# A change to a kernel

A Trainium2 kernel in raw Bass. Each change is traced through the code before it is run; then its result is given, and at the end why.

## The inputs

From the reference program:

~~~python
D_MODEL = 1024
BATCH = 1
SEQ = 256
DEPTH = 1
GRID_W = 64
CTX_LEN = 256
HEAD_DIM = 64
N_Q_HEADS = 8
N_KV_HEADS = 2
Q_GROUP = N_Q_HEADS // N_KV_HEADS
ATT_Q_W = N_Q_HEADS * HEAD_DIM
ATT_KV_W = N_KV_HEADS * HEAD_DIM
Q_BLOCK = 128
ROPE_THETA = 10000.0
ROPE_AXIS_DIM = HEAD_DIM // 2
HY_W = D_MODEL // 4
HY_ORDER = 2
HY_SHORT = 3
HY_BANDS = 16
HY_EMB = 2 * HY_BANDS + 1
HY_FFN = 64
HY_DECAY_TARGET = 1e-2
HY_DECAY_SHORT_PCT = 0.3
HY_DECAY_LONG_PCT = 1.5
FN_GROUPS = 4
FN_GROUP_W = D_MODEL // 16
FN_W = FN_GROUPS * FN_GROUP_W
MIX_W = ATT_Q_W + HY_W + FN_W
N_BRANCH = 3
OFF_Q = 0
OFF_K = OFF_Q + ATT_Q_W
OFF_V = OFF_K + ATT_KV_W
OFF_HY = OFF_V + ATT_KV_W
OFF_FN = OFF_HY + (HY_ORDER + 1) * HY_W
OFF_GATE = OFF_FN + FN_W
IN_W = OFF_GATE + N_BRANCH * D_MODEL
N_EXPERTS = 16
EXPERT_FF = 2 * D_MODEL
CAPACITY_FACTOR = 2
EPS = 1e-6
DEPTH_2 = 2
RWKV_WIDTH = D_MODEL // 4
RWKV_HEADS = RWKV_WIDTH // HEAD_DIM
RWKV_DECAY_LORA = 64
RWKV_ICLR_LORA = 64
MLA_V = 64
def setup_inputs(seed=0):
    out = dict(first_inputs(seed))
    for name, value in second_inputs(seed + 1).items():
        if name != "x":
            out[name + "_2"] = value
    return out
def setup_inputs(seed=0):
    import zlib
    import numpy as np
    out = dict(_drawn_inputs(seed))
    spreads = {}
    factors = {'ctx': 3.986,
     'norm1_g': 5.975,
     'norm2_g': 6.934,
     'q_gain': 8.0,
     'k_gain': 8.0,
     'hy_short_b': 7.852,
     'hy_f_b1': 6.227,
     'hy_f_b2': 5.088,
     'hy_f_freq': 8.0,
     'rwkv_w_up_2': 8.0,
     'rwkv_a_up_2': 3.103,
     'rwkv_k_k_2': 5.522,
     'rwkv_k_a_2': 5.595,
     'rwkv_ln_g_2': 8.0,
     'rwkv_ln_b_2': 8.0,
     'mla_q_norm_g_2': 8.0,
     'mla_kv_norm_g_2': 8.0,
     'ret_gn_g_2': 7.663}
    for name, (base, spread) in spreads.items():
        noise = np.random.default_rng([zlib.crc32(name.encode()), seed]).standard_normal(out[name].shape)
        drawn = base * np.exp(spread * noise) if base else spread * noise
        out[name] = jnp.asarray(drawn.astype(out[name].dtype))
    for name, factor in factors.items():
        out[name] = (out[name] * factor).astype(out[name].dtype)
    return out
~~~

## The kernel

This version passes the check below. Parts that the changes do not touch are left out, as marked.

~~~python
from contextlib import ExitStack
import numpy as np
import concourse.bass as bass
from concourse import mybir
P = 128
D = 1024
KD = D // P
T = 256
NT = T // P
HEAD = 64
E = 16
CAP = 2 * T // E
# ... lines 13 to 28 left out
MUL, ADD, SUB, MAX = ALU.mult, ALU.add, ALU.subtract, ALU.max
def shape_tables():
# ... lines 31 to 107 left out
    out["tri"] = np.stack([s_ < t_, s_ > t_, s_ <= t_, s_ > t_], 1)
# ... lines 109 to 111 left out
    out["slots"] = np.broadcast_to(np.arange(1, CAP + 1), (P, CAP))
# ... lines 113 to 115 left out
PACKS = dict(
    mixer_consts=dict(tri=(4, P), level_fwd=(8, P), level_bwd=(8, P), ahead=(NT, T), behind=(NT, T),
# ... lines 118 to 123 left out
    at, out = 0, {}
# ... lines 125 to 162 left out
    at, out = 0, {}
# ... lines 164 to 167 left out
def host_layout(i):
    def pad(a):
        return np.concatenate([a, np.zeros((P - a.shape[0],) + a.shape[1:], a.dtype)], 0)
    rows = lambda a: a.reshape(-1, P, a.shape[-1]).transpose(1, 0, 2).reshape(P, -1)
# ... lines 172 to 188 left out
    o["small1"] = np.concatenate([pad(i["hy_f_w1"][0]), pad(i["hy_f_w2"][0]), pad(i["hy_f_w3"][0]),
                                  rows(i["w_router"][0])], 1)
    o["positions"] = np.broadcast_to(i["positions_2"].reshape(1, T), (P, T))
# ... lines 192 to 199 left out
    tiles = np.concatenate([wi[..., :kpe], wi[..., kpe + 32:], wi[..., kpe:kpe + 32], gap,
                            np.zeros(wi.shape[:2] + (P,), wi.dtype)], 2).reshape(*wi.shape[:2], 24, P)
    o["w_in_2"] = panels(tiles[:, :, [j for pair in IN_PAIRS for j in pair]].reshape(*wi.shape[:2], -1), 16)
    o["w_out_2"] = panels(i["w_out_2"], 16)
    o["vec2"] = np.stack([np.concatenate([
# ... lines 205 to 208 left out
        np.broadcast_to(i["ret_log_rate_2"][l].reshape(1, 8), (P, 8))], 1) for l in range(2)])
    o["small2"] = np.stack([np.concatenate([
        i["rwkv_w_up_2"][l].reshape(P, 256), i["rwkv_a_up_2"][l].reshape(P, 256), i["rwkv_g_up_2"][l],
        rows(i["mla_w_uq_2"][l]), rows(i["mla_w_ukv_2"][l])], 1) for l in range(2)])
# ... lines 213 to 236 left out
class Arena:
    def __init__(self, ring, cols):
        self.ring, self.at, self.cols = ring, 0, cols
    def take(self, *dims, rows=P):
# ... lines 241 to 243 left out
        a = self.ring[0:rows, self.at:self.at + n]
# ... lines 245 to 257 left out
def attention(nc, c, ps, ar, q_of, k_of, v_of, out_of, n_heads, n_keys):
    kt = n_keys // P
    with Stage(nc, "attention") as st:
# ... lines 261 to 265 left out
        scored, lowest, exped, inverted, scaled, turned, copied, mixed, stored = (st.sem(n) for n in (
            "scored", "lowest", "exped", "inverted", "scaled", "turned", "copied", "mixed", "stored"))
        units = [(h, t) for h in range(n_heads) for t in range(NT)]
        with st.block() as block:
            @block.tensor
            def _(pe):
                def scores(u):
                    h, t = units[u]
                    if u >= 4:
                        pe.wait_ge(exped, u - 3)
                    pe.matmul(ps[u % 4][:, 0:n_keys], q_of(h, t), k_of(h), start=True, stop=True).then_inc(scored, 1)
                def turn(u):
                    pe.wait_ge(scaled, u + 1)
                    if u >= 2:
                        pe.wait_ge(copied, u - 1)
# ... lines 281 to 284 left out
                def mix(h):
                    pe.wait_ge(copied, 2 * h + 2)
                    if h >= 2:
                        pe.wait_ge(stored, h - 1)
# ... lines 289 to 301 left out
            def _(ve):
                def head(u):
                    ve.wait_ge(scored, u + 1)
                    if u >= 4:
                        ve.wait_ge(exped, u - 3)
                    ve.tensor_reduce(low[:, u % 4:u % 4 + 1], ps[u % 4][:, 0:n_keys], AX.X, MAX,
                                     negate=True).then_inc(lowest, 1)
                def tail(u):
                    ve.wait_ge(exped, u + 1)
# ... lines 311 to 320 left out
            def _(sc):
                def turn_out(u):
# ... lines 323 to 326 left out
                    sc.activation(probT[:, h % 2, :, t * P:(t + 1) * P],
                                  ps[4 + u % 2][:, 0:n_keys].rearrange("p (j n) -> p j n", n=P),
                                  ACT.Copy).then_inc(copied, 1)
                def store(h):
                    sc.wait_ge(mixed, h + 1)
                    o = out_of(h)
                    sc.activation(o[1], ps[6 + h % 2][o[0]:o[0] + HEAD, 0:T], ACT.Copy).then_inc(stored, 1)
                for u in range(len(units) + 6):
                    if u < len(units):
# ... lines 336 to 338 left out
                        sc.activation(prob[:, u % 4], ps[u % 4][:, 0:n_keys], ACT.Exp, bias=low[:, u % 4:u % 4 + 1],
                                      accum_out=tot[:, u % 4:u % 4 + 1]).then_inc(exped, 1)
# ... lines 341 to 355 left out
class LongConv:
    def __init__(self, sems, c, ps, bufs, cst, spec, n, z, bias, gate, out):
        self.c, self.ps, self.cst, self.n, self.z, self.bias, self.gate, self.out = c, ps, cst, n, z, bias, gate, out
        self.turned, self.copied, self.transformed, self.products, self.mixed, self.inverse, self.gated = sems
# ... lines 360 to 367 left out
    def pe_transform(self, pe):
        pe.wait_ge(self.copied, self.n + 1)
# ... lines 370 to 382 left out
    def dve_copy(self, ve):
        ve.wait_ge(self.turned, self.n + 1)
        ve.tensor_copy(self.zt, self.ps[0].rearrange("p (a b) -> p a b", b=T)).then_inc(self.copied, 1)
    def dve_mix(self, ve):
        f1, f2, s, bank = self.f1, self.f2, self.spec, lambda f: self.ps[1 + f][:, 0:T]
# ... lines 388 to 406 left out
        self.cst, self.positions, self.tables = cst, positions, tables
# ... lines 408 to 435 left out
def project_in(nc, c, ps, ring, extra, I, cst, tables, xT, hT, vec, cond, mod, gain, proj, kv, spare, in_slots, in_loaded,
               consts_here):
    with Stage(nc, "project_in") as st:
# ... lines 439 to 446 left out
        rows = st.sb("rows", [P, 2 * P])
# ... lines 448 to 452 left out
        slots, turns, first, tiles = 6, 3, 2, 4
# ... lines 454 to 456 left out
        with st.block() as block:
# ... lines 458 to 473 left out
            def _(pe):
# ... lines 475 to 482 left out
                def turn(n):
# ... lines 484 to 486 left out
                    for j in range(2):
                        mm = pe.transpose(ps[7][:, j * P:(j + 1) * P], rows[:, j * P:(j + 1) * P], c["ident"])
# ... lines 489 to 511 left out
            def _(sc):
# ... lines 513 to 515 left out
                def tile_rows(n):
# ... lines 517 to 519 left out
                    sc.activation(rows, ps[5][:, 0:2 * P], ACT.Copy).then_inc(rows_out, 1)
# ... lines 521 to 562 left out
def project_out(nc, c, ps, I, ring, extra, early, late, xT, h, mod, gain, proj, mix, router, expert_slots, expert_loaded,
                final_g, t, cond, kv, spec, ctx_h):
    with Stage(nc, "project_out") as st:
# ... lines 566 to 576 left out
        rows = st.sb("rows", [P, 2 * P])
# ... lines 578 to 584 left out
        with st.block() as block:
            @block.sync
            def _(sp):
                for slot, src, sem in late:
                    sp.dma_start(slot, src).then_inc(sem, 16)
# ... lines 590 to 609 left out
            def _(pe):
# ... lines 611 to 618 left out
                def turn(n):
# ... lines 620 to 622 left out
                    for j in range(2):
                        mm = pe.transpose(ps[7][:, j * P:(j + 1) * P], rows[:, j * P:(j + 1) * P], c["ident"])
# ... lines 625 to 650 left out
            def _(sc):
                for q in range(KD):
                    d.act_added(sc, q, 0, 0)
                    if q in sum_behind:
# ... lines 655 to 657 left out
                        sc.activation(rows, ps[5][:, 0:2 * P], ACT.Copy).then_inc(rows_out, 1)
# ... lines 659 to 704 left out
def prepare_heads(nc, c, ps, ar, cst, vec, q, kv, k_other, v_tok):
# ... lines 706 to 710 left out
    with Stage(nc, "heads") as st:
# ... lines 712 to 714 left out
        with st.block() as block:
# ... lines 716 to 743 left out
            def _(ve):
# ... lines 745 to 750 left out
                for g, w in enumerate((1, 2, 2)):
                    tiles = lambda a: a[:, 0:w * T].rearrange("p (a b) -> p a b", b=T)
                    wide = lambda a: a.unsqueeze(1).broadcast_to([P, w, T])
# ... lines 754 to 760 left out
def hyena_fourier(nc, c, ps, ar, cst, vec, spec, x, fx, hy_out, fn_out, early):
# ... lines 762 to 765 left out
    with Stage(nc, "hyena") as st:
        sems = [st.sem(n) for n in ("turned", "copied", "transformed", "products", "mixed", "inverse", "gated")]
# ... lines 768 to 773 left out
        with st.block() as block:
            @block.sync
            def _(sp):
                for slot, src, sem in early:
                    sp.dma_start(slot, src).then_inc(sem, 16)
# ... lines 779 to 849 left out
def moe(nc, c, ps, cst, hT, place_of, x_sel, slot, slot_loaded, src, xT, gate, pool, w_ff, ff_here, x_gain):
# ... lines 851 to 853 left out
    with Stage(nc, "moe") as st:
# ... lines 855 to 874 left out
        highest, exped, shared, turned, chain, placed, placed_t, numbers_here = (
            st.sem(k) for k in ("highest", "exped", "shared", "turned", "chain", "placed", "placed_t", "numbers_here"))
# ... lines 877 to 886 left out
        with st.block() as block:
            @block.sync
            def _(sp):
                sp.dma_start(numbers, cst["slots"]).then_inc(numbers_here, 16)
                for u in range(6, slots):
                    sp.dma_start(slot[u], src[0, u]).then_inc(slot_loaded[u], 16)
                for r in range(slots, 2 * n):
                    sp.wait_ge(panel_done, r - slots + 1)
                    sp.dma_start(slot[r % slots], src[r // n, r % n]).then_inc(slot_loaded[r % slots], 16)
                sp.dma_start(ff_slot(pool, 0), w_ff[0]).then_inc(ff_here[0], 16)
                with sp.Fori(1, E // 2) as i:
                    for r in range(2 * n):
                        sp.wait_ge(panel_done, i * 2 * n + (r + 1 - slots))
                        sp.dma_start(slot[r % slots], src[i * 2 + r // n, r % n]).then_inc(slot_loaded[r % slots], 16)
# ... lines 901 to 1016 left out
            def _(sc):
# ... lines 1018 to 1030 left out
                for t in range(NT):
                    sc.wait_ge(highest, NT)
                    sc.activation(e1[:, t], ps[t][:, 0:E], ACT.Exp, bias=top[:, t:t + 1],
                                  accum_out=tot[:, t:t + 1]).then_inc(exped, 1)
# ... lines 1035 to 1042 left out
                for t in range(NT):
                    sc.wait_ge(weighted, t + 1)
                    sc.activation(w_tok[:, t, :, 1:4], w_tok[:, t, :, 0:1].broadcast_to([P, E, 3, CAP]), ACT.Copy)\
# ... lines 1046 to 1058 left out
            def _(ve):
# ... lines 1060 to 1080 left out
                ve.wait_ge(exped, NT)
# ... lines 1082 to 1097 left out
                for lo, hi in ((0, head), (head, E)):
                    for t in range(NT):
                        ve.tensor_tensor(sel[:, t, lo:hi], placeT[:, t, lo:hi].unsqueeze(2).broadcast_to([P, hi - lo, CAP]),
                                         numbers.unsqueeze(1).broadcast_to([P, hi - lo, CAP]), ALU.is_equal)\
                            .then_inc(chosen, 1)
                ve.wait_ge(h_turned, 4)
                for t in range(NT):
                    ve.wait_ge(chosen, NT + t + 1)
                    ve.tensor_tensor(w_tok[:, t, :, 0], sel[:, t], aff[:, t].unsqueeze(2).broadcast_to([P, E, CAP]),
# ... lines 1107 to 1132 left out
class Dense:
    def __init__(self, st, c, ring, ps, xT, hT, name, buffers=None, loaded=None, before=0):
        self.c, self.ps, self.xT, self.hT = c, ps, xT, hT
        self.before = before
# ... lines 1137 to 1163 left out
    def act_root(self, sc, m, sums=KD):
        sc.wait_ge(self.summed, sums * (m + 1))
        _, _, bank = self.norm(m)
# ... lines 1167 to 1170 left out
    def act_square_folded(self, sc, m, k):
        if k >= 4:
            sc.wait_ge(self.folded, 6 * m + max(1, k - 4))
        elif m:
# ... lines 1175 to 1182 left out
        _, _, bank = self.norm(m)
# ... lines 1184 to 1190 left out
        _, out, _ = self.norm(m)
# ... lines 1192 to 1195 left out
    def act_norm(self, sc, m, shift, sums=KD):
# ... lines 1197 to 1203 left out
        x, out, _ = self.norm(m)
# ... lines 1205 to 1210 left out
    def dve_lead_shift(self, ve, shift):
        ve.tensor_copy(self.lead[:, :, T:T + 1], shift[:, 0:KD].unsqueeze(2)).then_inc(self.led, 1)
    def dve_lead(self, ve, q, gain):
        ve.tensor_scalar(self.lead[:, q, 0:T], self.xT[:, q], gain[:, q:q + 1], None, MUL).then_inc(self.led, 1)
    def pe_lead(self, pe, w, m, sums, order=range(8)):
# ... lines 1216 to 1224 left out
    def dve_lead_out(self, ve, outs, col):
        for j in range(2):
            bank = self.ps[(0, 7)[j]]
            ve.tensor_copy(col[:, j:j + 1], bank[:, T:T + 1])
            ve.tensor_tensor(outs[j], bank[:, 0:T], self.rstd, MUL).then_inc(self.lead_scaled, 1)
    def pe_lead_pair(self, pe, m, sums, order=range(8)):
# ... lines 1231 to 1233 left out
    def act_lead_gate(self, sc, col):
        sc.wait_ge(self.lead_scaled, 1)
        sc.activation(self.silu[:, 0], self.silu[:, 0], ACT.Silu, bias=col[:, 0:1]).then_inc(self.silu_done, 1)
    def dve_lead_gate(self, ve, hid, col):
        ve.wait_ge(self.panel_done, 1)
        self.dve_lead_out(ve, (self.silu[:, 0], hid[:, 0]), col)
        ve.wait_ge(self.lead_scaled, 2)
        ve.wait_ge(self.silu_done, 1)
        ve.scalar_tensor_tensor(hid[:, 0], hid[:, 0], col[:, 1:2], self.silu[:, 0], ADD, MUL).then_inc(self.bank_free, 1)
# ... lines 1243 to 1282 left out
    def dve_add(self, ve, q, n, gain, norm, m, lead_gain=None):
# ... lines 1284 to 1289 left out
        elif q >= 2:
# ... lines 1291 to 1296 left out
class LayerIn:
    def __init__(self, st, c, l, ring, buffers, ff_here, ps, xT, hT, cond, vec, small, mod, gain, proj, mix, consts, cst,
# ... lines 1299 to 1309 left out
        rows = st.sb("rows", [P, 3, 2 * P])
        acc = consts[:, 0:3 * D].rearrange("p (t n) -> p t n", t=3)
        at = SLOTS * BLK * P
# ... lines 1313 to 1346 left out
        gate_made, gate_out, v_turned, v_copied, halves, exped, q_ready = (
            st.sem(n) for n in ("gate_made", "gate_out", "v_turned", "v_copied", "halves", "exped", "q_ready"))
# ... lines 1349 to 1384 left out
        def turn(pe, n):
# ... lines 1386 to 1388 left out
            for j in range(2):
                mm = pe.transpose(ps[7][:, j * P:(j + 1) * P], rows[:, n % 3, j * P:(j + 1) * P], c["ident"])
# ... lines 1391 to 1505 left out
        def tile_rows(sc, n):
# ... lines 1507 to 1509 left out
            sc.activation(rows[:, n % 3], ps[5][:, 0:2 * P], ACT.Copy).then_inc(rows_out, 1)
        def scalar(sc, beside_last):
# ... lines 1512 to 1575 left out
            for u in range(4):
                for n in range(NT):
                    col = slice(n * P, (n + 1) * P)
                    plus, minus = hb[:, u, n, 0:1], hb[:, u, n, 1:2]
                    sc.activation(b["e1"][:, u, col], cx[:, u, col], ACT.Exp, bias=plus, scale=-rate)
                    sc.activation(b["e2"][:, u, col], cs[:, u, col], ACT.Exp, bias=minus, scale=rate)
                    if u < 2:
                        sc.activation(b["e3"][:, u, col], cs[:, u, col], ACT.Exp, bias=plus, scale=-rate)
            sc.activation(b["ehalf"], hb[:, :, :, 1], ACT.Exp).then_inc(exped, 1)
# ... lines 1585 to 1630 left out
        def vector(ve):
# ... lines 1632 to 1707 left out
            for u in range(4):
                for n in range(NT):
                    col = slice(n * P, (n + 1) * P)
                    m = ve.tensor_tensor_scan(cs[:, u, col], b["sw"][:, u, col], c["zeros"], 0.0, ADD, ADD)
# ... lines 1712 to 1733 left out
            ve.wait_ge(exped, 1)
# ... lines 1735 to 1750 left out
            ve.tensor_copy(b["k"][HEAD:96], ps[7][HEAD:96, 0:T].unsqueeze(1).broadcast_to([32, 8, T]))
            wide = lambda x: x.unsqueeze(1).broadcast_to([96, 2, T])
# ... lines 1753 to 1770 left out
class LayerOut:
    def __init__(self, st, c, l, ring, buffers, ff_here, ps, xT, hT, mod, gain, mix, hid, out_slots, w_ff, after, lead):
# ... lines 1773 to 1775 left out
        col = st.sb("out_col", [P, 2])
# ... lines 1777 to 1820 left out
        def scalar(sc):
# ... lines 1822 to 1827 left out
            d.act_lead_gate(sc, col)
# ... lines 1829 to 1837 left out
        def vector(ve):
# ... lines 1839 to 1846 left out
            d.dve_lead_gate(ve, hid, col)
# ... lines 1848 to 1869 left out
class Store:
    def __init__(self, st, c, ring, buffers, ps, xT, hT, gain, rows, out):
        d = self.d = Dense(st, c, ring, ps, xT, hT, "store", buffers, [])
        gained, turned, by_act, by_dve, stored = (st.sem(n) for n in ("gained", "turned", "by_act", "by_dve", "stored"))
        outs = out.rearrange("(t p) (h d) -> p t h d", p=P, h=2)
        root, rstd = d.root[:, 0:NT], d.root[:, 2:2 + NT]
        bank = lambda t, h: ps[(0, 1, 2, 7)[2 * h + t]]
# ... lines 1877 to 1883 left out
        def sums(pe):
            pe.wait_ge(d.folded, 6)
            pe.wait_ge(d.squared, KD)
            for t in range(NT):
                col = slice(t * P, (t + 1) * P)
                pe.matmul(ps[6][:, t:t + 1], d.rstd[:, col], c["ones"][:, 0:1], start=True, stop=False)
                mm = pe.matmul(ps[6][:, t:t + 1], d.sq[:, 3, col], c["ones"][:, 0:1], start=False, stop=True)
# ... lines 1891 to 1894 left out
        def scalar(sc):
# ... lines 1896 to 1899 left out
            for t in range(NT):
                sc.activation(rows[:, t, 0], bank(t, 0), ACT.Identity, scale=rstd[:, t:t + 1]).then_inc(by_act, 1)
        def vector(ve):
# ... lines 1903 to 1905 left out
            for t in range(NT):
                ve.tensor_scalar(rows[:, t, 1], bank(t, 1), rstd[:, t:t + 1], None, MUL).then_inc(by_dve, 1)
        def sync(sp):
            for t in range(NT):
                sp.wait_ge(by_act, t + 1)
                sp.dma_start(outs[:, t, 0], rows[:, t, 0]).then_inc(stored, 16)
                sp.wait_ge(by_dve, t + 1)
                sp.dma_start(outs[:, t, 1], rows[:, t, 1]).then_inc(stored, 16)
            sp.wait_ge(stored, 64)
        self.sync, self.tensor, self.scalar, self.vector = sync, tensor, scalar, vector
        self.dve_chunk, self.turn = dve_chunk, turn
class Spectrum:
    def __init__(self, st, c, ps, cst, src, vec, spec):
        self.c, self.ps, self.cst, self.src, self.vec, self.spec = c, ps, cst, src, vec, spec
# ... lines 1920 to 1923 left out
        self.masked = st.sb("masked", [P, P])
# ... lines 1925 to 1937 left out
    def sync_first(self, sp):
        sp.dma_start(self.small, self.src).then_inc(self.first_here, 16)
        sp.dma_start(self.feats, self.cst["hy_feats"]).then_inc(self.first_here, 16)
    def sync_later(self, sp):
        for dst, name in ((self.window, "hy_window"), (self.masked, "ones_but_first"), (self.dft, "dft_filter")):
            sp.dma_start(dst, self.cst[name]).then_inc(self.later_here, 16)
# ... lines 1944 to 1958 left out
    def pe_sizes(self, pe):
        pe.wait_ge(self.sized, 1)
        pe.wait_ge(self.later_here, 48)
        for j in range(4):
            mm = pe.matmul(self.ps[0], self.masked if j == 2 else self.c["ones"], self.size[:, j % 2, j // 2],
# ... lines 1964 to 1987 left out
    def dve_window(self, ve):
        ve.wait_ge(self.later_here, 48)
        for t in range(NT):
            for j in range(2):
                ve.wait_ge(self.filtered, 2 * t + j + 1)
                ve.tensor_tensor(self.filt[:, t, j].rearrange("p (o c) -> p o c", o=2),
                                 self.ps[2 + 2 * t + j].rearrange("p (o c) -> p o c", o=2),
                                 self.window[:, t].unsqueeze(1).broadcast_to([P, 2, T]), MUL)\
# ... lines 1996 to 2004 left out
def front(nc, c, ps, ring, extra, I, cst, vec, cond, xT, ctxT, hT, mod, gain, spec, slots, loaded, consts, consts_here):
    v = lambda k: vec[:, V1[k][0]:V1[k][1]]
    n_panels, per_tile, width, tiles = 8, KD // 2, 2 * P, 2
    rows = hT.rearrange("p k n -> p (k n)").rearrange("p (g t d) -> p g t d", g=2, t=NT)
    streams = ((xT, hT[:, :, 0:T]), (ctxT, hT[:, :, T:2 * T]))
    with Stage(nc, "front") as st:
        spectrum = Spectrum(st, c, ps, cst, I["small1"][:, 0:SM1["router"][0]], vec, spec)
        sums = st.sb("sums", [P, width])
# ... lines 2013 to 2016 left out
        ident_here, turned_x, copied, panel_done, sums_out, turned, added = (
            st.sem(k) for k in ("ident_here", "turned_x", "copied", "panel_done", "sums_out", "turned", "added"))
# ... lines 2019 to 2024 left out
        with st.block() as block:
            @block.sync
            def _(sp):
                sp.dma_start(c["ident"], cst["ident"]).then_inc(ident_here, 16)
                for g, src in enumerate((I["x"], I["ctx"])):
                    for t in range(NT):
                        sp.dma_start(rows[:, g, t], src[t * P:(t + 1) * P, :]).then_inc(row_here[2 * g + t], 16)
# ... lines 2032 to 2046 left out
            def _(pe):
# ... lines 2048 to 2067 left out
                for n, (g, t, h) in enumerate(jobs):
                    pe.wait_ge(row_here[2 * g + t], 16)
                    if n >= 4:
                        pe.wait_ge(copied, n - 3)
                    for k in range(4):
                        f = (4 * h + k) * P
                        mm = pe.transpose(ps[2 + n % 4][:, k * P:(k + 1) * P], rows[:, g, t, f:f + P], c["ident"])
# ... lines 2075 to 2097 left out
            def _(sc):
# ... lines 2099 to 2103 left out
                def squares(g):
                    for k in range(KD):
                        sc.wait_ge(copied, 4 * g + 4)
# ... lines 2107 to 2130 left out
            def _(ve):
# ... lines 2132 to 2139 left out
                for n, (g, t, h) in enumerate(jobs):
                    ve.wait_ge(turned_x, n + 1)
                    ve.tensor_copy((xT, ctxT)[g][:, 4 * h:4 * h + 4, t * P:(t + 1) * P],
                                   ps[2 + n % 4].rearrange("p (k n) -> p k n", n=P)).then_inc(copied, 1)
# ... lines 2144 to 2168 left out
    ring = pool[:, KD * 2 * T:KD * 2 * T + RING_COLS]
# ... lines 2170 to 2197 left out
            more = s2.sb("more", [P, 4 * D])
# ... lines 2199 to 2205 left out
class Mixers:
    def __init__(self, st, c, l, ring, ps, cst, proj, tables, vec, xT, gate, mix, b, mark, slots, loaded, w_out, enter):
        sem = lambda k: st.sem(f"m{l}_{k}")
        scored, lowest, exped, inverted, scaled, turned, copied, mixed, stored = (sem(n) for n in (
            "scored", "lowest", "exped", "inverted", "scaled", "turned", "copied", "mixed", "stored"))
        swapped, by_sin, by_cos, tok_turned, tok_out = (sem(n) for n in (
            "swapped", "by_sin", "by_cos", "tok_turned", "tok_out"))
        made, masked, first_off, xt_ready, offs = (sem(n) for n in ("made", "masked", "first_off", "xt_ready", "offs"))
# ... lines 2214 to 2225 left out
        rows_of = lambda half: slice(half * HEAD, (half + 1) * HEAD)
# ... lines 2227 to 2230 left out
        prob = ring[:, mark:mark + 4 * T].rearrange("p (a b) -> p a b", b=T)
        probT = ring[:, mark + 4 * T:mark + 8 * T].rearrange("p (a b c) -> p a b c", a=2, b=NT)
        tok = ring[:, 0:8 * P].rearrange("p (a b c) -> p a b c", a=2, b=2)
        abT, akT, t1 = four(8 * P), four(24 * P), four(40 * P)
        bkT, bbT, xt = four(mark), four(mark + 16 * P), four(mark + 32 * P)
        turned_x = t1.rearrange("p a b c -> p (a b c)").rearrange("p (a b) -> p a b", b=T)[:, 0:4]
        score = t1.rearrange("p a b c -> p a (b c)").rearrange("p a (t n) -> p a t n", t=NT)
        ret_values = ring[:, mark + 48 * P:mark + 52 * P].rearrange("p (t n) -> p t n", t=NT)
        decay = [ring[:, at:at + 2 * T].rearrange("p (t n) -> p t n", t=NT)
                 for at in (28 * T, 30 * T, mark + 26 * T, mark + 28 * T)]
        off = four(MIXED_AT + 9 * T)
        rhs, neg_p = (ring[:, MIXED_AT + (21 + 4 * m) * T:MIXED_AT + (25 + 4 * m) * T]
                      .rearrange("p (a b c) -> p a b c", a=4, b=4) for m in range(2))
        x_inv = four((SLOTS + 1) * BLK * P)
        n_sq, n_root = (ring[:, at:at + 4 * T].rearrange("p (m a b) -> p m a b", m=2, a=2) for at in (2 * T, 6 * T))
        ret_x, gates, ret_y, bonus, y_gain = (proj[:, a:e] for a, e in ((14, 18), (20, 22), (9, 11), (11, 13), (22, 24)))
# ... lines 2247 to 2252 stand in the diff
        score_bank = lambda u: ps[(0, 3, 1, 2)[u % 4]]
        turn_bank = lambda u: ps[4 + u % 2]
# ... lines 2255 to 2261 stand in the diff
        halves = lambda g: (low_rows, high_rows) if g // 2 == 0 else (high_rows, low_rows)
        levels = (cst["level_fwd"], cst["level_bwd"])
        mask = lambda g, n: levels[g // 2][:, n].unsqueeze(1).broadcast_to([P, 4, P])
        part = lambda i, j: ps[i][:, j * P:(j + 1) * P]
        quad = lambda i: ps[i].rearrange("p (a b) -> p a b", b=P)
        order = [(0, 0), (1, 1), (0, 1), (1, 0)]
        head = lambda half, pair: slice((2 * pair + half) * HEAD, (2 * pair + half + 1) * HEAD)
        read_bank = lambda n, half: ps[((0, 2), (1, 5))[n][half]]
        early_bank = lambda q: ps[(6, 5)[q % 2]]
        mean_bank, sum_bank = (ps[0], ps[4]), (ps[1], ps[3])
        normed = (y, ret_y)
        def sync(sp):
# ... lines 2274 to 2277 left out
        def scores(pe, u):
# ... lines 2279 to 2281 left out
            if u >= 4:
                pe.wait_ge(exped, u - 3)
# ... lines 2284 to 2294 left out
        def tensor(pe):
            def turn(u):
                pe.wait_ge(scaled, u + 1)
                if u >= 2:
                    pe.wait_ge(copied, u - 1)
# ... lines 2300 to 2302 left out
            def values(h):
                pe.wait_ge(copied, 2 * h + 2)
                if h >= 2:
                    pe.wait_ge(stored, h - 1)
# ... lines 2307 to 2317 left out
            for u in range(n_units + 5):
# ... lines 2319 to 2323 left out
                    turn(u - 3)
                if u == n_units:
                    pe.wait_ge(exped, 13)
                    turn_tok(1, ps[0])
                if u == n_units + 1:
                    pe.wait_ge(exped, 14)
                    for j in range(4):
                        mm = pe.transpose(ps[3][:, j * P:(j + 1) * P], proj[:, 18 + j % 2, j // 2 * P:(j // 2 + 1) * P],
                                          c["ident"])
                    mm.then_inc(tok_turned, 1)
                if u == n_units + 3:
                    pe.wait_ge(exped, 16)
                    turn_tok(0, ps[2])
# ... lines 2337 to 2354 stand in the diff
                    pe.wait_ge(tok_out, 3)
                else:
                    pe.wait_ge(updated, n - 3)
                if n >= 2:
                    pe.wait_ge(x_made, n - 1)
                for j in range(4):
                    mm = pe.transpose(part(2 + n % 2, j), xt[:, n % 4, j], c["ident"])
                mm.then_inc(x_turned, 1)
            def first(n):
                if n < steps - 4:
                    pe.wait_ge(offs, n + 1)
                pe.wait_ge(x_made, n + 1)
# ... lines 2367 to 2373 stand in the diff
                        mm = pe.matmul(part(n % 2, j), off[:, n % 4, j], x_inv[:, n % 4, j], start=True, stop=True)
                    else:
                        mm = pe.matmul(part(n % 2, j)[q, p], abT[p, n % 4, j, q], x_inv[p, n % 4, j, p], start=True,
                                       stop=True)
                mm.then_inc(t1_made, 1)
            def second(n):
                pe.wait_ge(t1_copied, n + 1)
# ... lines 2381 to 2387 stand in the diff
                        mm = pe.matmul(part(4 + n % 2, j), t1[:, n % 4, j], xt[:, n % 4, j], start=True, stop=True)
                    else:
                        mm = pe.matmul(part(4 + n % 2, j)[p, q], t1[q, n % 4, j, p], xt[q, n % 4, j, q], start=True,
                                       stop=True)
                mm.then_inc(product_made, 1)
            def early_out(q):
                w = slots[q // 2].rearrange("p (b n) -> p b n", n=P)
                if q % 2 == 0:
                    pe.wait_ge(loaded[q // 2], 16 * l + 16)
                if q >= 2:
                    pe.wait_ge(out_added, q - 1)
                elif q == 1:
                    pe.wait_ge(updated, steps)
                else:
                    pe.wait_ge(masked, n_products)
# ... lines 2403 to 2405 left out
            def tell(s, from_state):
                d, n = order[s]
                for half in range(2):
                    if s and not from_state:
                        pe.wait_ge(rhs_out, 2 * (s - 1) + half + 1)
                    elif not s:
                        pe.wait_ge(t1_copied, steps - 1 + half)
                    for pair in range(2):
                        o = ps[half][:, pair * HEAD:(pair + 1) * HEAD]
                        if from_state:
                            mm = pe.matmul(o, kh[rows_of(half), 2 * d + pair, n * P:(n + 1) * P],
                                           state[rows_of(half), d, pair], start=False, stop=True, skip_group_check=True)
                        else:
                            mm = pe.matmul(o, akT[:, 2 * d + n, 2 * half + pair], v_tok[:, n, head(half, pair)],
                                           start=pair == 0, stop=s < 2, skip_group_check=True)
# ... lines 2421 to 2434 left out
            def carry(s):
                d, n = order[s]
                pe.wait_ge(negated, s + 1)
                for half in range(2):
                    for pair in range(2):
                        ch = slice(pair * P + half * HEAD, pair * P + half * HEAD + HEAD)
                        o = ps[3 + d][rows_of(half), pair * HEAD:(pair + 1) * HEAD]
                        pe.matmul(o, tok[:, 0, d, ch], v_tok[:, n, head(half, pair)], start=True, stop=False)
                        mm = pe.matmul(o, tok[:, 1, d, ch], neg_p[:, 2 * d + n, 2 * half + pair], start=False, stop=True)
                mm.then_inc(carried, 1)
            def ret_score(h):
                rows = rows_of(h % 2)
# ... lines 2447 to 2451 left out
                for t in range(NT):
                    mm = pe.matmul(ps[7][:, t * T:(t + 1) * T], proj[rows, 16 + h // 2, t * P:(t + 1) * P],
                                   proj[rows, 14 + h // 2], start=True, stop=True)
                mm.then_inc(ret_scored, 1)
            def ret_values_of(h):
                pe.wait_ge(weighted, h + 1)
                for t in range(NT):
                    mm = pe.matmul(ps[3 + h // 2][rows_of(h % 2), T:2 * T], ret_values[:, t, h * HEAD:(h + 1) * HEAD],
                                   score[:, h, t], start=t == 0, stop=t == NT - 1)
                mm.then_inc(ret_mixed, 1)
            def read_chunks(n):
                for half in range(2):
                    for pair in range(2):
                        o = read_bank(n, half)[rows_of(half), pair * P:(pair + 1) * P]
                        for d in range(2):
                            g, j = 2 * d + n, 2 * half + pair
                            pe.matmul(o, v_tok[:, n, head(half, pair)], bkT[:, g, j], start=pair == d == 0, stop=False,
                                      skip_group_check=True)
                            pe.matmul(o, neg_p[:, g, j], bbT[:, g, j], start=False, stop=False, skip_group_check=True)
            def read_states(n):
                for half in range(2):
                    for pair in range(2):
                        o = read_bank(n, half)[rows_of(half), pair * P:(pair + 1) * P]
                        mm = pe.matmul(o, state[rows_of(half), 1 - n, pair],
                                       rh[rows_of(half), 2 * (1 - n) + pair, n * P:(n + 1) * P], start=False, stop=True,
# ... lines 2477 to 2492 left out
            for n in range(steps + 1):
# ... lines 2494 to 2499 left out
                if n == 4:
                    pe.wait_ge(multiplied, 2)
                    pe.wait_ge(masked, n_products)
# ... lines 2503 to 2549 left out
        def exponent(sc, u):
# ... lines 2551 to 2553 left out
            sc.activation(prob[:, u % 4], score_bank(u)[:, 0:T], ACT.Exp, bias=low[:, u % 4:u % 4 + 1],
                          accum_out=tot[:, u % 4:u % 4 + 1]).then_inc(exped, 1)
# ... lines 2556 to 2558 left out
        def scalar(sc):
            def turn_out(u):
# ... lines 2561 to 2564 left out
                sc.activation(probT[:, h % 2, :, t * P:(t + 1) * P],
                              turn_bank(u)[:, 0:T].rearrange("p (j n) -> p j n", n=P), ACT.Copy).then_inc(copied, 1)
            def store(h):
                sc.wait_ge(mixed, h + 1)
                sc.activation(mix[head_rows(h), 2 + h // 2], mix_bank(h)[head_rows(h), 0:T], ACT.Copy).then_inc(stored, 1)
            for u in range(n_units + 6):
# ... lines 2571 to 2576 left out
                if u == n_units + 2:
                    sc.wait_ge(tok_turned, 1)
                    sc.activation(tok[:, 1], ps[0].rearrange("p (a b) -> p a b", b=2 * P), ACT.Copy).then_inc(tok_out, 1)
                if u == n_units + 3:
                    sc.wait_ge(tok_turned, 2)
                    sc.activation(ret_values.rearrange("p t (k n) -> p (t k) n", n=P), quad(3), ACT.Copy)\
                        .then_inc(tok_out, 1)
                if u == n_units + 4:
                    sc.wait_ge(tok_turned, 3)
                    sc.activation(tok[:, 0], ps[2].rearrange("p (a b) -> p a b", b=2 * P), ACT.Copy).then_inc(tok_out, 1)
# ... lines 2587 to 2630 left out
        def vector(ve):
            link = Chain(ve, chain)
            def lowest_of(u):
                ve.wait_ge(scored, u + 1)
                if u >= 4:
                    ve.wait_ge(exped, u - 3)
                ve.tensor_reduce(low[:, u % 4:u % 4 + 1], score_bank(u)[:, 0:T], AX.X, MAX, negate=True)\
                    .then_inc(lowest, 1)
            def scale(u):
                ve.wait_ge(exped, u + 1)
# ... lines 2641 to 2643 left out
            def rotate(n):
                j = n % 2
                x, to = ret_x[:, 2 * j:2 * j + 2], turned_x[:, 2 * j:2 * j + 2]
                wide = lambda a: a.unsqueeze(1).broadcast_to([P, 2, T])
                if n < 2:
                    ve.wait_ge(swapped, 2)
                    ve.tensor_tensor(to, ps[6 + j].rearrange("p (a b) -> p a b", b=T), wide(tables[:, 0, 1]), MUL)\
                        .then_inc(by_sin, 1)
                elif n < 4:
                    ve.tensor_tensor(x, x, wide(tables[:, 0, 0]), MUL).then_inc(by_cos, 1)
                else:
                    ve.wait_ge(by_cos, j + 1)
                    ve.wait_ge(by_sin, 2)
                    ve.tensor_tensor(x, x, to, ADD).then_inc(by_cos, 1)
            for u in range(n_units + 1):
                if u < n_units:
                    lowest_of(u)
                if u >= 1:
                    scale(u - 1)
# ... lines 2663 to 2676 stand in the diff
                    for j in range(2):
                        ve.scalar_tensor_tensor(bonus[:, j], r[:, j], v("r_k", j), k[:, j], MUL, MUL).then_inc(multiplied, 1)
                if n == 2:
                    ve.wait_ge(rated, 1)
                    ve.tensor_scalar(lg, lg, -1.0, None, MUL).then_inc(signed, 1)
                    ve.wait_ge(signed, 1)
                    ve.wait_ge(opened, 1)
                    for j in range(2):
                        ve.tensor_scalar(gates[:, j], gates[:, j], v("gn_g", j), None, MUL)
                if n == 6:
                    ve.wait_ge(bonus_summed, 1)
                    ve.tensor_tensor(bonus, ps[7].rearrange("p (a b) -> p a b", b=T), vv, MUL).then_inc(bonus_out, 1)
                if n == 7:
# ... lines 2690 to 2710 left out
            for s, (d, n) in enumerate(order):
# ... lines 2712 to 2721 left out
                if s < 2:
                    ve.wait_ge(carried, s + 1)
                    for pair in range(2):
                        u = 2 * d + pair
                        ve.tensor_scalar(state[:, d, pair], ps[3 + d][:, pair * HEAD:(pair + 1) * HEAD],
# ... lines 2727 to 2736 left out
                ve.wait_ge(read, n + 1)
                ve.tensor_copy(y[0:HEAD, :, n * P:(n + 1) * P],
                               read_bank(n, 0)[0:HEAD, 0:2 * P].rearrange("p (a b) -> p a b", b=P)).then_inc(y_by_dve, 1)
            ve.wait_ge(rooted, 1)
            link(ve.reciprocal(flat(n_root[:, 1]), flat(n_root[:, 1])))
            ve.tensor_tensor(ret_mix_rows, ret_y, n_root[:, 1], MUL).then_inc(ret_done, 1)
            centre(0, 2)
            ve.wait_ge(squared, 2)
            link(ve.tensor_tensor(y, y, y_gain, MUL))
            ve.wait_ge(rooted, 2)
            link(ve.reciprocal(flat(n_root[:, 0]), flat(n_root[:, 0])))
            link(ve.tensor_tensor(y, y, n_root[:, 0], MUL))
            ve.tensor_tensor(rwkv_mix, y, bonus, ADD)
# ... lines 2750 to 2756 stand in the diff
                pool.tensor_tensor(xt[:, g], c["ident"].unsqueeze(1).broadcast_to([P, 4, P]), xt[:, g], SUB)\
                    .then_inc(xt_ready, 1)
        self.sync, self.tensor, self.scalar, self.vector, self.gpsimd = sync, tensor, scalar, vector, gpsimd
        self.tensor_beside, self.scalar_beside = tensor_beside, scalar_beside
def mixer_buffers(tr, ring, mix):
    at, b = MIXED_AT, {}
    tiles = lambda first, n: ring[:, first:first + n * T].rearrange("p (a b) -> p a b", b=T)
    for name, n in dict(zs=9, sw=4, a=4, kh=4, kt=4, bt=4, rh=4).items():
        b[name] = tiles(at, n)
        at += n * T
    mark = at
    for name, n in dict(kk=2, sq=2, root=2, cs=4, cx=4, kmod=4).items():
        b[name] = tiles(at, n)
# ... lines 2770 to 2780 left out
    return b, mark
def dense_buffers(st):
    return [st.sb(k, [P, n, T]) for k, n in (("sq", 4), ("root", 1), ("rstd", 1), ("silu", 3))]
def second_block(nc, c, ps, pool, I, cst, vec1, cond, xT, tables, t, ff_here, out):
# ... lines 2785 to 2787 left out
    ring = pool[:, KD * T:]
    small = ring[:, MIX_COLS:]
    with Stage(nc, "trunk") as tr:
# ... lines 2791 to 2798 left out
        b, mark = mixer_buffers(tr, ring, mix)
# ... lines 2800 to 2808 left out
        def mixers(st, l, enter):
            return Mixers(st, c, l, ring, ps, cs, proj, tables, vec, xT, mod[:, 40:48], mix, b, mark, w_out_slots, w_out_here,
# ... lines 2811 to 2929 left out
~~~

## The check

Each version is built for the chip and then run in the instruction-level simulator with its race detector on. The run must end, and the outputs must be finite and agree with the reference within bounds. A version can fail by a data race, a semaphore race, a deadlock, NaN or inf, wrong values, a read of memory that it has not written, or a refusal by the build. The simulator fills memory that was never written with NaN and refuses most reads of bytes that still belong to an earlier tile. The race detector takes semaphore waits and drains, with what follows from them, as order. Queue order serves between TensorE's matmuls and transposes, except in the row-tile case below; on another engine it does not order a compute instruction's write after an earlier compute instruction's read, whatever the distance. It also counts as data races, when nothing orders them, two engines on one PSUM bank and 32-partition quadrant, reads included; two matmuls from different row tiles of one tiling mode into one bank and quadrant; and two Pool instructions in which different Q7 cores both read or both write the same 16 partitions, the cores being counted from each operand's start partition. A wait on an engine's compute instruction covers its earlier compute instructions. Most reads of SBUF or PSUM bytes last written under another tensor's name are refused, padding included.

## Change 1, to the kernel above

~~~diff
--- before.py
+++ after.py
@@ -2247,6 +2247,7 @@
         zs, kh, rh, v_tok, ehalf = b["zs"], b["kh"], b["rh"], b["v_tok"], b["ehalf"]
         r, k, vv, y = (zs[:, 2 * j:2 * j + 2] for j in range(4))
         y_gate, rwkv_mix, ret_mix_rows = b["gate"], mix[:, 0:2], mix[:, 6:8]
+        kind_pairs = [ring[:, at:at + 32 * P].rearrange("p (k a b c) -> p k a b c", k=2, a=4, b=4) for at in (8 * P, mark)]
         kinds = ((b["bt"], kh, abT), (b["kt"], kh, akT), (b["kt"], rh, bkT), (b["bt"], rh, bbT))
         n_units = 16
         units = [(h, t) for h in range(8) for t in range(NT)]
@@ -2255,7 +2256,7 @@
         mix_bank = lambda h: ps[6 + h % 2]
         head_rows = lambda h: rows_of(h % 2)
         product_bank = lambda m: ps[(5, 6, 7, 1, 4, 0)[m % 6]]
-        n_products = 32
+        n_products = 16
         last = 6
         steps = 4 * last
         full, low_rows, high_rows = slice(0, P), slice(0, HEAD), slice(HEAD, P)
@@ -2337,18 +2338,21 @@
             def products(g):
                 d, n = g // 2, g % 2
                 col = slice(n * P, (n + 1) * P)
-                for i in range(8):
-                    m = 8 * g + i
-                    src, dst, _ = kinds[i // 2]
-                    rows = rows_of(i % 2)
-                    if m >= 6:
-                        pe.wait_ge(masked, m - 5)
-                    elif m:
-                        pe.wait_ge(*((stored, 7), (stored, 8), (exped, 15), (copied, 15), (tok_out, 1))[m - 1])
-                    for pair in range(2):
-                        mm = pe.matmul(product_bank(m)[:, pair * P:(pair + 1) * P], src[rows, 2 * d + pair, col],
-                                       dst[rows, 2 * d + pair, col], start=True, stop=True)
-                    mm.then_inc(made, 1)
+                for i in range(2):
+                    for half in range(2):
+                        m = 4 * g + 2 * i + half
+                        if m >= 6:
+                            pe.wait_ge(masked, m - 5)
+                        elif m:
+                            pe.wait_ge(*((stored, 7), (stored, 8), (exped, 15), (copied, 15), (tok_out, 1))[m - 1])
+                    for j in range(4):
+                        src, dst, _ = kinds[2 * i + j // 2]
+                        for half in range(2):
+                            rows, m = rows_of(half), 4 * g + 2 * i + half
+                            mm = pe.matmul(product_bank(m)[:, j * P:(j + 1) * P], src[rows, 2 * d + j % 2, col],
+                                           dst[rows, 2 * d + j % 2, col], start=True, stop=True)
+                            if j == 3:
+                                mm.then_inc(made, 1)
             def turn_x(n):
                 if n < 4:
                     pe.wait_ge(xt_ready, n + 1)
@@ -2367,7 +2371,7 @@
                 if n >= 2:
                     pe.wait_ge(t1_copied, n - 1)
                 else:
-                    pe.wait_ge(masked, (n_products - 2, n_products - 4)[n])
+                    pe.wait_ge(masked, (n_products - 4, n_products)[n])
                 p, q = halves(n % 4)
                 for j in range(4):
                     if n < steps - 4:
@@ -2381,7 +2385,7 @@
                 if n >= 2:
                     pe.wait_ge(updated, n - 1)
                 else:
-                    pe.wait_ge(masked, (n_products - 3, n_products - 1)[n])
+                    pe.wait_ge(masked, (n_products - 5, n_products - 3)[n])
                 p, q = halves(n % 4)
                 for j in range(4):
                     if n < steps - 4:
@@ -2663,14 +2667,14 @@
                 if 1 <= u < 7:
                     rotate(u - 1)
             for g in range(4):
-                for i in range(8):
-                    m = 8 * g + i
-                    tri = cst["tri"][:, g // 2 + (2 if i >= 4 else 0)].unsqueeze(1).broadcast_to([P, 2, P])
+                for i in range(4):
+                    m, half = 4 * g + i, i % 2
+                    tri = cst["tri"][:, g // 2 + (2 if i >= 2 else 0)].unsqueeze(1).unsqueeze(1).broadcast_to([P, 2, 2, P])
                     ve.wait_ge(made, m + 1)
-                    ve.tensor_tensor(kinds[i // 2][2][:, g, 2 * (i % 2):2 * (i % 2) + 2],
-                                     product_bank(m)[:, 0:2 * P].rearrange("p (a b) -> p a b", b=P), tri, MUL)\
+                    ve.tensor_tensor(kind_pairs[i // 2][:, :, g, 2 * half:2 * half + 2],
+                                     product_bank(m).rearrange("p (a b c) -> p a b c", a=2, b=2), tri, MUL)\
                         .then_inc(masked, 1)
-                ve.wait_ge(masked, 8 * g + 2)
+                ve.wait_ge(masked, 4 * g + 2)
                 ve.tensor_tensor(off[:, g], abT[:, g], mask(g, 1), MUL).then_inc(offs, 1)
             def between(n):
                 if n == 1:
@@ -2750,7 +2754,7 @@
         def gpsimd(pool):
             for g in range(4):
                 firsts = levels[g // 2][:, 0]
-                pool.wait_ge(masked, 8 * g + 2)
+                pool.wait_ge(masked, 4 * g + 2)
                 pool.tensor_tensor(xt[:, g], abT[:, g], firsts.unsqueeze(1).broadcast_to([P, 4, P]), MUL)\
                     .then_inc(first_off, 1)
                 pool.wait_ge(first_off, g + 1)
~~~

### Trace

1. Hunks in order.
 - `kind_pairs`: two ring views of 32P columns, at 8P and at `mark`.
 - `n_products` goes from 32 to 16.
 - `products(g)`: four full-bank products per g, with the waits for both halves hoisted; touches `made`, `masked`, banks 5,6,7,1,4,0.
 - `first` and `second`: new `masked` thresholds for banks 0, 1, 4, 5.
 - DVE mask loop: four 3-free-dimension `tensor_tensor` per g, then a wait at `4 * g + 2`.
 - Pool: the wait becomes `4 * g + 2`.

2. Do the views match the old names? `abT, akT, t1 = four(8 * P), four(24 * P), four(40 * P)`, and `four` is used with four blocks of four P columns, 16P in all. `kind_pairs[0]` starts at 8P with k stride 16P: k=0 is abT (8P to 24P), k=1 is akT (24P to 40P). `kind_pairs[1]` at `mark` gives bkT, then bbT at `mark + 16 * P`. This agrees with `kinds[0..1]` and `kinds[2..3]`. All views slice the same tensor `ring`, so no other tensor's name appears and nothing passes the old extent.

3. Does the content reach the right block? PE with g=0, i=0: j=0,1 take kind 0 (bt, kh), pairs 0,1; j=2,3 take kind 1 (kt, kh), pairs 0,1. Half 0 goes to m=0, half 1 to m=1. DVE with i=1 has m=1, half=1, `kind_pairs[0][:, :, 0, 2:4]`; the bank view is (kind 2, pair 2, P). The old destination was `2 * (i % 2) + pair`, the same. For g=3, PE i=1, half=1: m=15, kinds 2 and 3; DVE i=3 has m=15, `kind_pairs[1]`, half 1. The tri offset `2 if i >= 2` selects the same pair of kinds as `i >= 4` did. Values match.

4. Operand legality. One bank is 2 KiB, 512 fp32; the last matmul writes columns 384:512, inside it. The DVE output, PSUM input and tri each have dims [P, 2, 2, P], three free dims; the ISA page names a 3-D pattern for tensor_tensor. The largest output step is 16P = 2048 elements, within 16 bits. Only one tensor input is in PSUM. tri gets two zero-step dims as an input, which repeats a read only. No objection.

5. Do two row tiles share a bank? K is 64, so half 0 and half 1 are different row tiles, and they now alternate matmul by matmul. Half equals m mod 2, and `product_bank` has period 6, which is even: banks 5, 7, 4 always get half 0 and banks 6, 1, 0 always half 1. m=0 and m=1 use banks 5 and 6; m=14 and 15 use 7 and 1. They never meet. Each matmul has start=True and finishes its own columns, so a later clear of bits in the same bank cannot disturb an accumulation.

6. First use of each bank.
 - m=0, bank 5: the last user is turn(15). `values(7)` waits `copied` 16, and m=2's `stored` 8 requires values(7) to precede products; so ACT's read is over.
 - m=1, bank 6: `stored` 7, head 6.
 - m=2, bank 7: `stored` 8, head 7.
 - m=3, bank 1: score u=14, `exped` 15.
 - m=4, bank 4: turn 14, `copied` 15.
 - m=5, bank 0: turn_tok(1), `tok_out` 1, whose read covers the whole bank.
 The upper halves are newly written, but each wait is for the end of the bank's last reader. The lowest reduction on DVE precedes `exped` through `lowest`.

7. Reuse and the counters. m=6 waits `masked` 1, m=7 waits 2, m=15 waits 10; each is the mask of m-6. `made` rises at j==3, half 0 then half 1, so it counts m in order. The TensorE page states matmuls complete in program order, so j=0..2 of that bank are covered. DVE for m waits made m+1.

8. Can hoisting deadlock? For m=4,5 PE waits `copied` 15 and `tok_out` 1 before either matmul. `tok_out` 1 needs `tok_turned` 1, issued by PE in the unit loop at u=16. For m=6,7, masked 2 needs made 2, already issued. For m=14,15, masked 10 needs made 10, issued in group g=2. DVE for g waits masked 4g+2, its own second mask of that g. No cycle.

9. Thresholds in `first`. Bank 0 is m%6==5: 5, 11, so masked 12 = 16-4, the value for n=0. Bank 1 is 3, 9, 15, so masked 16 = `n_products`, for n=1. `second`: bank 4 is 4, 10, so 11 = 16-5; bank 5 is 0, 6, 12, so 13 = 16-3. All four are exact. The last uses of banks 6 and 7 are m=13 and m=14; `early_out` q=0 and the n==4 step wait `n_products`, 16.

10. Writes now happen earlier in relation to products; is anything still live there? bkT and bbT lie over prob and probT (`mark` to `mark + 16 * P`) and beyond. DVE first writes them after made 3, which follows `stored` 8 and `exped` 15. The readers of prob and probT are PE turns and values, all before those matmuls; ACT's probT writes are covered by `copied` 16 through values(7). DVE's own scaling of prob was waited by PE through `scaled`. bbT at `mark + 16 * P` overlays cs, whose printed users are earlier layer-in work. akT is now written from made 1, after `stored` 7 rather than 8; no printed ACT access between those two touches ring 24P to 28P (tok is 0 to 8P, t1 begins at 40P). Omitted lines in scalar and ret_score could use `masked` or these columns; they decide nothing here.

11. Readers of abT: g is complete after m=4g and 4g+1, that is masked 4g+2. Pool and the `off` multiply both wait exactly that, e.g. 14 for g=3. The next g writes other columns, abT[:, g+1]. PE's later reads of akT, bkT and bbT follow the wait for masked 16 at n==4. In `first(0)`, off[:,0] has `offs` 1, and `x_made` follows the Pool result.

12. rhs and neg_p overlay kt and bt, whose readers are `turn_tok` and the products; `tell(0)` begins after t1 copies that follow full masking, so the overlay stays safe. No semaphore gains a second incrementing engine.

13. Weighing: the riskiest new access is the full-bank product with alternating row tiles, closed by the even bank period in `product_bank` and by `pe.wait_ge(masked, m - 5)`. The recomputed thresholds are exact, the layouts agree and no cycle exists. The forecast is that it passes; the residue is the omitted lines.

Verdict before the run: it passes the check (chance of passing: 90 in 100).

### Result

The version passed the check. It also gave the right result on a Trainium2 chip.

## Why change 1 passed

A near version failed with a data race:

~~~text
PsumBankConflict: PSUM bank conflict (core 0): PE WRITE(bank5) and the earlier PE WRITE(bank5) both use PSUM bank 5, partitions 0-31, and nothing orders them: the earlier instruction is PE instruction #3534 and engine PE is only synchronized with PE instructions through #3526. PSUM collision: two Tensor Engine matmuls from different row tiles (stationary operands at SBUF partitions 0 and 64, tiling mode 64x128) write the same PSUM bank quadrant (partitions 0-127 and 0-127) without ordering. The PE array runs different row tiles of one tiling mode concurrently; on trn2 this is NRT error 1004 (PSUM_COLLISION) at 4 or more fp32 columns per matmul and silently wrong sums at 1-2 columns.
[cut]
~~~

From that version to this one (the hunks that bear on the fault; one other is left out):

~~~diff
--- before.py
+++ after.py
@@ -2248,4 +2248,5 @@
         r, k, vv, y = (zs[:, 2 * j:2 * j + 2] for j in range(4))
         y_gate, rwkv_mix, ret_mix_rows = b["gate"], mix[:, 0:2], mix[:, 6:8]
+        kind_pairs = [ring[:, at:at + 32 * P].rearrange("p (k a b c) -> p k a b c", k=2, a=4, b=4) for at in (8 * P, mark)]
         kinds = ((b["bt"], kh, abT), (b["kt"], kh, akT), (b["kt"], rh, bkT), (b["bt"], rh, bbT))
         n_units = 16
@@ -2338,18 +2339,19 @@
                 d, n = g // 2, g % 2
                 col = slice(n * P, (n + 1) * P)
-                for i in range(4):
-                    m = 4 * g + i
-                    src, dst, _ = kinds[i]
-                    if m >= 6:
-                        pe.wait_ge(masked, m - 5)
-                    elif m:
-                        pe.wait_ge(*((stored, 7), (stored, 8), (exped, 15), (copied, 15), (tok_out, 1))[m - 1])
+                for i in range(2):
                     for half in range(2):
-                        rows = rows_of(half)
-                        for pair in range(2):
-                            j = 2 * half + pair
-                            mm = pe.matmul(product_bank(m)[:, j * P:(j + 1) * P], src[rows, 2 * d + pair, col],
-                                           dst[rows, 2 * d + pair, col], start=True, stop=True)
-                    mm.then_inc(made, 1)
+                        m = 4 * g + 2 * i + half
+                        if m >= 6:
+                            pe.wait_ge(masked, m - 5)
+                        elif m:
+                            pe.wait_ge(*((stored, 7), (stored, 8), (exped, 15), (copied, 15), (tok_out, 1))[m - 1])
+                    for j in range(4):
+                        src, dst, _ = kinds[2 * i + j // 2]
+                        for half in range(2):
+                            rows, m = rows_of(half), 4 * g + 2 * i + half
+                            mm = pe.matmul(product_bank(m)[:, j * P:(j + 1) * P], src[rows, 2 * d + j % 2, col],
+                                           dst[rows, 2 * d + j % 2, col], start=True, stop=True)
+                            if j == 3:
+                                mm.then_inc(made, 1)
             def turn_x(n):
                 if n < 4:
@@ -2667,10 +2669,11 @@
             for g in range(4):
                 for i in range(4):
-                    m = 4 * g + i
-                    tri = cst["tri"][:, g // 2 + (2 if i >= 2 else 0)].unsqueeze(1).broadcast_to([P, 4, P])
+                    m, half = 4 * g + i, i % 2
+                    tri = cst["tri"][:, g // 2 + (2 if i >= 2 else 0)].unsqueeze(1).unsqueeze(1).broadcast_to([P, 2, 2, P])
                     ve.wait_ge(made, m + 1)
-                    ve.tensor_tensor(kinds[i][2][:, g], product_bank(m).rearrange("p (a b) -> p a b", b=P), tri, MUL)\
+                    ve.tensor_tensor(kind_pairs[i // 2][:, :, g, 2 * half:2 * half + 2],
+                                     product_bank(m).rearrange("p (a b c) -> p a b c", a=2, b=2), tri, MUL)\
                         .then_inc(masked, 1)
-                ve.wait_ge(masked, 4 * g + 1)
+                ve.wait_ge(masked, 4 * g + 2)
                 ve.tensor_tensor(off[:, g], abT[:, g], mask(g, 1), MUL).then_inc(offs, 1)
             def between(n):
~~~

It could most easily have broken where two row tiles meet in one PSUM bank. With K of 64, `rows_of(0)` and `rows_of(1)` put the stationary operands at partitions 0 and 64. The skill pages and the message give the rule: matmuls from different row tiles of one tiling mode must not write one bank and quadrant without ordering, and queue order does not serve.

This version keeps the halves apart with `m = 4 * g + 2 * i + half`. Half is m mod 2, and `product_bank` has period 6, so banks 5, 7, 4 take only half 0 and banks 6, 1, 0 only half 1. A bank therefore holds two kinds of one half, and `kind_pairs[i // 2][:, :, g, 2 * half:2 * half + 2]` puts them back in the blocks that the old code filled.

The near version had `m = 4 * g + i` and wrote `for half in range(2)` into `product_bank(m)`, both halves in one bank with no wait between. Its message names bank 5 and partitions 0 and 64, which fits m = 0, 6 or 12; likely m = 0, which comes first. The starting kernel was protected by `rows = rows_of(i % 2)` with one half per m and the same bank cycle.

The trace in hindsight. The forecast was right. Step 5 decided it: the even bank period gives each bank one row tile, and the near version's message confirms that this is the live hazard.

Step 10 holds in "touches ring 24P to 28P": akT as a whole is 24P to 40P, but before the wait for `stored` 8 at m = 2 only its g = 0 block, 24P to 28P, can be written. The printed ACT accesses miss it in that window, because `tok` ends at 8P. Step 10 is incomplete in "overlays cs": bbT runs from `mark + 16 * P` to `mark + 32 * P`, and by the sizes in `mixer_buffers` that covers the second half of cs, all of cx and the first half of kmod.

Step 2 rested on the left-out definition of `four`, and step 10 on left-out scalar lines. The pass settles both doubts for the simulator, and the correct chip result shows no harm there. The recounted thresholds in step 9, masked 16, 12, 11 and 13, hold.

To carry over. When half-array matmuls are packed into fuller PSUM banks, list for each bank which partitions the stationary operands start at, over the whole bank cycle; two row tiles of one tiling mode in one bank and quadrant need an ordering wait, an explicit drain or separate banks.
